# A change to a kernel

A Trainium2 kernel in Tile for eight cores. Each change is traced through the code before it is run; then its result is given, and at the end why.

## The reference

~~~python
import jax, jax.numpy as jnp
from jax import lax
import numpy as np
D_MODEL = 1024
BATCH = 1
SEQ = 1024
DEPTH = 1
N_META = 16
ROPE_THETA = 10000.0
EPS = 1e-6
BLOCK_Q = 128
MLA_HEADS = 8
MLA_Q_RANK = 256
MLA_KV_RANK = 128
MLA_NOPE_DIM = 64
MLA_ROPE_DIM = 32
MLA_QK_DIM = MLA_NOPE_DIM + MLA_ROPE_DIM
MLA_V_DIM = 64
DSA_HEADS = 8
DSA_HEAD_DIM = 64
IDX_HEADS = 8
IDX_DIM = 64
TOPK_MAX = 256
MIX_WIDTH = MLA_HEADS * MLA_V_DIM + DSA_HEADS * DSA_HEAD_DIM
IN_SIZES = (MLA_Q_RANK, MLA_KV_RANK, MLA_ROPE_DIM,
            DSA_HEADS * DSA_HEAD_DIM, DSA_HEADS * DSA_HEAD_DIM, DSA_HEADS * DSA_HEAD_DIM,
            IDX_HEADS * IDX_DIM, IDX_DIM, IDX_HEADS)
C_IN = sum(IN_SIZES)
D_FF_RAW = -(-8 * D_MODEL // 3)
D_FF = -(-D_FF_RAW // 256) * 256
kernel_name = 'hybrid_mla_dsa_meta_layer'
def rmsnorm(x, g):
    x32 = x.astype(jnp.float32)
    y = x32 * lax.rsqrt(jnp.mean(x32 * x32, axis=-1, keepdims=True) + EPS)
    return (y * g.astype(jnp.float32)).astype(x.dtype)
def rope(x, pos):
    half = x.shape[-1] // 2
    inv = jnp.power(ROPE_THETA, -jnp.arange(half, dtype=jnp.float32) / half)
    ang = pos.astype(jnp.float32)[:, None] * inv[None, :]
    cos = jnp.cos(ang)[:, None, :]
    sin = jnp.sin(ang)[:, None, :]
    x32 = x.astype(jnp.float32)
    x1, x2 = x32[..., :half], x32[..., half:]
    return jnp.concatenate([x1 * cos - x2 * sin, x2 * cos + x1 * sin], axis=-1).astype(x.dtype)
def to_blocks(a):
    b, tp = a.shape[0], a.shape[1]
    return a.reshape((b, tp // BLOCK_Q, BLOCK_Q) + a.shape[2:]).swapaxes(0, 1)
def from_blocks(a):
    a = a.swapaxes(0, 1)
    return a.reshape((a.shape[0], a.shape[1] * a.shape[2]) + a.shape[3:])
def causal_block_attention(q, k, v):
    tp = q.shape[1]
    scale = q.shape[-1] ** -0.5
    kpos = jnp.arange(tp)
    def one_block(args):
        qb, blk = args
        qpos = blk * BLOCK_Q + jnp.arange(BLOCK_Q)
        s = jnp.einsum('bqhd,bkhd->bhqk', qb, k, preferred_element_type=jnp.float32) * scale
        s = jnp.where((kpos[None, :] <= qpos[:, None])[None, None], s, -jnp.inf)
        p = jax.nn.softmax(s, axis=-1).astype(v.dtype)
        return jnp.einsum('bhqk,bkhd->bqhd', p, v)
    out = lax.map(one_block, (to_blocks(q), jnp.arange(tp // BLOCK_Q)))
    return from_blocks(out)
def indexed_sparse_attention(q, k, v, q_idx, k_idx, w_idx, topk):
    tp = q.shape[1]
    scale = q.shape[-1] ** -0.5
    idx_scale = IDX_DIM ** -0.5
    kpos = jnp.arange(tp)
    def one_block(args):
        qb, qib, wib, blk = args
        qpos = blk * BLOCK_Q + jnp.arange(BLOCK_Q)
        causal = kpos[None, :] <= qpos[:, None]
        logits = jnp.einsum('bqhd,bkd->bqhk', qib, k_idx, preferred_element_type=jnp.float32) * idx_scale
        score = jnp.einsum('bqh,bqhk->bqk', wib.astype(jnp.float32), jax.nn.relu(logits))
        score = jnp.where(causal[None], score, -jnp.inf)
        _, sel = lax.top_k(score, topk)
        valid = sel <= qpos[None, :, None]
        k_sel = jax.vmap(lambda kb, ib: kb[ib])(k, sel)
        v_sel = jax.vmap(lambda vb, ib: vb[ib])(v, sel)
        s = jnp.einsum('bqhd,bqkhd->bhqk', qb, k_sel, preferred_element_type=jnp.float32) * scale
        s = jnp.where(valid[:, None], s, -jnp.inf)
        p = jax.nn.softmax(s, axis=-1).astype(v.dtype)
        return jnp.einsum('bhqk,bqkhd->bqhd', p, v_sel)
    out = lax.map(one_block, (to_blocks(q), to_blocks(q_idx), to_blocks(w_idx), jnp.arange(tp // BLOCK_Q)))
    return from_blocks(out)
def hybrid_mixer(u, pos, topk, w_in, q_norm_g, w_uq, kv_norm_g, w_ukv, w_o):
    b, tp, _ = u.shape
    proj = u @ w_in
    splits = [int(v) for v in np.cumsum(IN_SIZES)[:-1]]
    c_q, c_kv, k_r, q_s, k_s, v_s, q_i, k_i, w_i = jnp.split(proj, splits, axis=-1)
    q = (rmsnorm(c_q, q_norm_g) @ w_uq).reshape(b, tp, MLA_HEADS, MLA_QK_DIM)
    q_mla = jnp.concatenate([q[..., :MLA_NOPE_DIM], rope(q[..., MLA_NOPE_DIM:], pos)], axis=-1)
    kv = (rmsnorm(c_kv, kv_norm_g) @ w_ukv).reshape(b, tp, MLA_HEADS, MLA_NOPE_DIM + MLA_V_DIM)
    k_rope = rope(k_r[:, :, None, :], pos)
    k_mla = jnp.concatenate([kv[..., :MLA_NOPE_DIM],
                             jnp.broadcast_to(k_rope, (b, tp, MLA_HEADS, MLA_ROPE_DIM))], axis=-1)
    v_mla = kv[..., MLA_NOPE_DIM:]
    o_mla = causal_block_attention(q_mla, k_mla, v_mla)
    q_s = rope(q_s.reshape(b, tp, DSA_HEADS, DSA_HEAD_DIM), pos)
    k_s = rope(k_s.reshape(b, tp, DSA_HEADS, DSA_HEAD_DIM), pos)
    v_s = v_s.reshape(b, tp, DSA_HEADS, DSA_HEAD_DIM)
    q_i = rope(q_i.reshape(b, tp, IDX_HEADS, IDX_DIM), pos)
    k_i = rope(k_i[:, :, None, :], pos)[:, :, 0, :]
    w_i = w_i * (IDX_HEADS ** -0.5)
    o_dsa = indexed_sparse_attention(q_s, k_s, v_s, q_i, k_i, w_i, topk)
    o = jnp.concatenate([o_mla.reshape(b, tp, MLA_HEADS * MLA_V_DIM),
                         o_dsa.reshape(b, tp, DSA_HEADS * DSA_HEAD_DIM)], axis=-1)
    return o @ w_o
def swiglu(u, w_gate, w_up, w_down):
    return (jax.nn.silu(u @ w_gate) * (u @ w_up)) @ w_down
def setup_float32(seed: int = 0) -> dict:
    key = jax.random.key(0)
    ks = jax.random.split(key, 16)
    f32 = jnp.float32
    def w(k, shape, fan_in):
        return jax.random.normal(k, shape, f32) * (fan_in ** -0.5)
    def g(k, shape):
        return 1.0 + 0.02 * jax.random.normal(k, shape, f32)
    return {
        'x': jax.random.normal(ks[0], (BATCH, SEQ, D_MODEL), f32),
        'meta_tokens': jax.random.normal(ks[1], (N_META, D_MODEL), f32),
        'attn_norm_g': g(ks[2], (DEPTH, D_MODEL)),
        'w_in': w(ks[3], (DEPTH, D_MODEL, C_IN), D_MODEL),
        'mla_q_norm_g': g(ks[4], (DEPTH, MLA_Q_RANK)),
        'w_uq': w(ks[5], (DEPTH, MLA_Q_RANK, MLA_HEADS * MLA_QK_DIM), MLA_Q_RANK),
        'mla_kv_norm_g': g(ks[6], (DEPTH, MLA_KV_RANK)),
        'w_ukv': w(ks[7], (DEPTH, MLA_KV_RANK, MLA_HEADS * (MLA_NOPE_DIM + MLA_V_DIM)), MLA_KV_RANK),
        'w_o': w(ks[8], (DEPTH, MIX_WIDTH, D_MODEL), MIX_WIDTH),
        'ffn_norm_g': g(ks[9], (DEPTH, D_MODEL)),
        'w_gate': w(ks[10], (DEPTH, D_MODEL, D_FF), D_MODEL),
        'w_up': w(ks[11], (DEPTH, D_MODEL, D_FF), D_MODEL),
        'w_down': w(ks[12], (DEPTH, D_FF, D_MODEL), D_FF),
        'final_norm_g': g(ks[13], (D_MODEL,)),
    }
def reference_float32(x, meta_tokens, attn_norm_g, w_in, mla_q_norm_g, w_uq, mla_kv_norm_g, w_ukv, w_o,
              ffn_norm_g, w_gate, w_up, w_down, final_norm_g):
    b, seq, _ = x.shape
    topk = min(TOPK_MAX, seq // 4)
    meta = jnp.broadcast_to(meta_tokens[None].astype(x.dtype), (b, N_META, D_MODEL))
    h = jnp.concatenate([meta, x], axis=1)
    t = h.shape[1]
    tp = -(-t // BLOCK_Q) * BLOCK_Q
    h = jnp.pad(h, ((0, 0), (0, tp - t), (0, 0)))
    pos = jnp.arange(tp, dtype=jnp.int32)
    for l in range(DEPTH):
        h = h + hybrid_mixer(rmsnorm(h, attn_norm_g[l]), pos, topk, w_in[l], mla_q_norm_g[l], w_uq[l],
                             mla_kv_norm_g[l], w_ukv[l], w_o[l])
        h = h + swiglu(rmsnorm(h, ffn_norm_g[l]), w_gate[l], w_up[l], w_down[l])
    h = rmsnorm(h, final_norm_g)
    return h[:, N_META:t]
_drawn_inputs = setup_float32
def setup_float32(seed=0):
    import zlib
    import numpy as np
    out = dict(_drawn_inputs(seed))
    spreads = {}
    factors = {'attn_norm_g': 5.028,
     'mla_q_norm_g': 8.0,
     'mla_kv_norm_g': 8.0,
     'ffn_norm_g': 3.887,
     'final_norm_g': 2.744}
    for name, (base, spread) in spreads.items():
        noise = np.random.default_rng([zlib.crc32(name.encode()), seed]).standard_normal(out[name].shape)
        drawn = base * np.exp(spread * noise) if base else spread * noise
        out[name] = __import__('jax').numpy.asarray(drawn.astype(out[name].dtype))
    for name, factor in factors.items():
        out[name] = (out[name] * factor).astype(out[name].dtype)
    return out
def setup_inputs():
    return {k: jnp.asarray(v).astype(jnp.bfloat16) for k, v in setup_float32(0).items()}
def reference(**inputs):
    out = reference_float32(**{k: v.astype(jnp.float32) for k, v in inputs.items()})
    return jax.tree.map(lambda v: v.astype(jnp.bfloat16), out)
~~~

## The kernel

This version passes the check below. Parts that the changes do not touch are left out, as marked.

~~~python
import ml_dtypes
import numpy as np
import concourse.bass as bass
from concourse import mybir
from concourse.libnrt import PhysicalAddress, get_dma_mask_from_physical, logical_to_physical_core_id
F32 = mybir.dt.float32
BF16 = mybir.dt.bfloat16
F16 = mybir.dt.float16
I32 = mybir.dt.int32
ALU = mybir.AluOpType
AF = mybir.ActivationFunctionType
AX = mybir.AxisListType
NEG = -1.0e30
EPS = 1e-6
NCORE = 8
NROUND = 11
def input_shard_spec():
    return {}
def _tables():
    def cs(pos, half):
        inv = np.power(np.float32(10000.0), -np.arange(half, dtype=np.float32) / np.float32(half)).astype(np.float32)
        ang = (pos.astype(np.float32)[:, None] * inv[None, :]).astype(np.float32).astype(np.float64)
        return np.cos(ang), np.sin(ang)
    def rows(pos):
        c, s = cs(pos, 32)
        c16, s16 = cs(pos, 16)
        return np.concatenate([c, c, -s, s, c16, c16, -s16, s16], axis=1)
# ... lines 28 to 37 left out
def kernel(tc, ins, outs):
    nc = tc.nc
    V, S, G, T, SY = nc.vector, nc.scalar, nc.gpsimd, nc.tensor, nc.sync
# ... lines 41 to 59 left out
    ):
        def f4(shape, dt=F32):
            return pf4.tile(shape, dt, name="f4", tag="f4")
        def f2(shape, dt=F32):
            return pf2.tile(shape, dt, name="f2", tag="f2")
        def b2(shape, dt=F16):
            return pb2.tile(shape, dt, name="b2", tag="b2")
        def W(shape):
            return pw.tile(shape, BF16, name="W", tag="W")
        def big(dt=F32, n=1024):
            return psb.tile([128, n], dt, name="big", tag="big")
        def sm(dt=F32, n=512):
            return pss.tile([128, n], dt, name="sm", tag="sm")
        def ac(dt=F32, n=512):
            return pss.tile([128, n], dt, name="ac", tag="ac")
        SYNC = mybir.DependencyInfo(mybir.DependencyClass.Sync, mybir.DependencyReason.DATA)
        def gate(dma, after):
            tc.add_manual_dep(dma.ins, after.ins.name, SYNC, reason="queue order")
        xb = cst.tile([128, 1024], BF16, name="xb")
        xmb = f2([16, 1024], BF16)
        tm = cst.tile([128, 256], F32, name="tm")
        tmm = cst.tile([128, 256], F32, name="tmm")
        eyeb = cst.tile([128, 128], BF16, name="eyeb")
        eyeh = cst.tile([128, 128], F16, name="eyeh")
        g8 = cst.tile([8, 128], BF16, name="g8")
        w_ki = wt.tile([128, 8, 72], BF16, name="w_ki")
        w_qi = W([128, 8, 512])
        gkv = cst.tile([128, 128], BF16, name="gkv")
        gq = cst.tile([128, 256], BF16, name="gq")
        w_kvr = wt.tile([128, 8, 160], BF16, name="w_kvr")
# ... lines 90 to 92 left out
        w_ukv = wt.tile([128, 1024], BF16, name="w_ukv")
        SY.dma_start(out=xb[:], in_=x.rearrange("o (i c) d -> (o c) i d", c=8)[bass.ds(pid, 1), :, :].rearrange("o i d -> (o i) d"))
        SY.dma_start(out=w_ki[:], in_=w_in[:, :, 2464:2536])
        S.dma_start(out=eyeb[:], in_=t_eyeb[:, :])
        S.dma_start(out=g8[:], in_=ins["attn_norm_g"][0].rearrange("(k p) -> k p", p=128))
        S.dma_start(out=xmb[:], in_=ins["meta_tokens"][:, :])
        warm = cst.tile([128, 1], F32, name="warm")
        mhalf = cst.tile([128, 1], F32, name="mhalf")
        V.memset(mhalf[:], -0.5)
        mone = cst.tile([128, 1], F32, name="mone")
        V.memset(mone[:], -1.0)
        two = cst.tile([128, 1], F32, name="two")
        V.memset(two[:], 2.0)
        S.activation(out=warm[:], in_=mhalf[:], func=AF.Square)
        SY.dma_start(out=tm[:], in_=t_main[bass.ds(pid, 1), :, :].rearrange("o i d -> (o i) d"))
        S.dma_start(out=eyeh[:], in_=t_eyeh[:, :])
        S.dma_start(out=tmm[:], in_=t_meta[:, :])
# ... lines 110 to 112 left out
        S.dma_start(out=gkv[:], in_=ins["mla_kv_norm_g"][0:1, :].to_broadcast([128, 128]))
        S.dma_start(out=gq[:], in_=ins["mla_q_norm_g"][0:1, :].to_broadcast([128, 256]))
        SY.dma_start(out=w_cq, in_=w_in[:, :, 0:256])
        w_ks, w_vs, w_qs = W([128, 8, 512]), W([128, 8, 512]), W([128, 8, 512])
        gf = cst.tile([128, 1024], BF16, name="gf")
        gfin = cst.tile([128, 1024], BF16, name="gfin")
        junk = wk.tile([128, 1040], BF16, name="junk")
        junk2 = wk.tile([128, 1040], BF16, name="junk2")
        def rstd(dst, ss, n, np_=128):
            V.tensor_scalar(out=dst, in0=ss, scalar1=1.0 / n, scalar2=EPS, op0=ALU.mult, op1=ALU.add)
            G.tensor_tensor(out=dst, in0=dst, in1=mhalf[0:np_, :], op=ALU.pow)
        st = cst.tile([128, 64], F32, name="st")
        stm = cst.tile([16, 16], F32, name="stm")
        uh = wk.tile([128, 8, 144], BF16, name="uh")
        ul = wk.tile([128, 8, 144], BF16, name="ul")
        uf = wk.tile([128, 8, 160], F16, name="uf")
        onesf = cst.tile([128, 128], F32, name="onesf")
        diag = cst.tile([128, 128], F32, name="diag")
        gT = cst.tile([128, 8], F32, name="gT")
        KIV = pw.tile([128, 2, 8, 256], F16, name="KIV", tag="W")
        KI, KV = KIV[:, 0], KIV[:, 1]
        KR = cst.tile([128, 8, 128], F16, name="KR")
        KS = pw.tile([128, 8, 512], F16, name="KS", tag="W")
        VS = W([128, 8, 512])
        w_o = [W([128, 4, 1024]) for _ in range(2)]
        kiM = cst.tile([128, 2, 16], F16, name="kiM")
        kvM = cst.tile([128, 256], F16, name="kvM")
        krM = cst.tile([128, 128], F16, name="krM")
        ksM = cst.tile([128, 4, 16], F16, name="ksM")
        vsM = cst.tile([128, 512], BF16, name="vsM")
        kiL = wk.tile([128, 256], F16, name="kiL")
        kvL = wk.tile([128, 256], F16, name="kvL")
        krL = wk.tile([128, 128], F16, name="krL")
        ksL = wk.tile([128, 512], F16, name="ksL")
        vsL = wk.tile([128, 512], BF16, name="vsL")
        qiT = wk.tile([128, 8, 128], F16, name="qiT", tag="qi2")
        cqT = wk.tile([128, 2, 128], F16, name="cqT")
        qT = wk.tile([128, 4, 8, 32], F16, name="qT")
        qaT = wk.tile([128, 4, 8, 32], F16, name="qaT")
        qsT = wk.tile([128, 4, 4, 2, 32], F16, name="qsT")
        wukT = wk.tile([64, 8, 128], BF16, name="wukT", tag="wk2")
        score = wk.tile([128, 1040], F32, name="score")
        mask = cst.tile([128, 1024], BF16, name="mask")
        mask4 = cst.tile([128, 1024], BF16, name="mask4")
        sel = cst.tile([128, 4, 4, 32], BF16, name="sel")
# ... lines 158 to 160 left out
        ET = mybir.EngineType
        ms = tc.manual_schedule(engines={ET.PE, ET.DVE, ET.Activation, ET.Pool})
        ms.__enter__()
        def send(slot, dst, src, pat="R p f -> S p R f", **kw):
            cc.remote_dma_broadcast_einops(dst, src, remote_sem=cc.sems[slot], repeat=pat, **kw)
            trig = cc.last_trigger
            cc.wait_inc(cc.sems[slot], 16, acquire=[dst])
            return trig
        SHUF = "R (b j) f -> S (R j) b f"
# ... lines 170 to 181 left out
        S.activation(out=junk[:, 0:1024], in_=xb[:], func=AF.Square, accum_out=st[:, 0:1])
# ... lines 183 to 190 left out
        def scaled_pe(r, n):
            V.tensor_scalar(out=diag[0:n, 0:n], in0=eyeh[0:n, 0:n], scalar1=r, scalar2=None, op0=ALU.mult)
            pr = ac()
            T.matmul(pr[:, 0:n], lhsT=onesf[0:n, :], rhs=diag[0:n, 0:n], start=True, stop=True)
            return pr
        def scaled(pr, src, n, lo):
            V.tensor_tensor(out=uf[:, :, lo:lo + n], in0=src, in1=pr[:, 0:n].unsqueeze(1).to_broadcast([128, 8, n]), op=ALU.mult)
        def proj(ps, w, lo, hi, both=False, meta=False, ks=range(8)):
            m = slice(128, 144) if meta else slice(0, 128)
            us = [uh, ul] if both else [uf]
            for k in ks:
                for j, u in enumerate(us):
                    T.matmul(ps, lhsT=u[:, k, m], rhs=w[:, k, lo:hi], start=(k == 0 and j == 0), stop=(k == 7 and j == len(us) - 1))
        def rope(out, src, nh, d, r, np_=128, tab=None, off=0, eng=None, add=None):
# ... lines 205 to 211 left out
            A = f2([128, 512])
            B = f2([128, 512])
            Av = A[0:np_, 0:nh * d].rearrange("p (n d) -> p n d", n=nh)
            Bv = B[0:np_, 0:nh * d].rearrange("p (n d) -> p n d", n=nh)
            def mul(o_, i_, t_):
                if r is None:
                    eng.tensor_tensor(out=o_, in0=i_, in1=t_, op=ALU.mult)
                else:
                    eng.scalar_tensor_tensor(out=o_, in0=i_, scalar=r, in1=t_, op0=ALU.mult, op1=ALU.mult)
# ... lines 221 to 225 left out
        def split_hl(r, np_, eng):
            d = wk2.tile([128, 4, 64], F16, name="kid")
            rb = r[0:np_, :].unsqueeze(1).to_broadcast([np_, 2, 64])
            eng.tensor_copy(d[0:np_, 0:2, :], rb)
            eng.tensor_tensor(out=d[0:np_, 2:4, :], in0=rb, in1=d[0:np_, 0:2, :], op=ALU.subtract)
            return d
        def ki_T(d, np_, dst):
            p2 = sm(F16, 1024)
            dv = d[0:np_].rearrange("p a b -> p (a b)")
            for j in range(2):
                T.transpose(p2[:, j * np_:(j + 1) * np_], dv[:, j * 128:(j + 1) * 128], eyeh[0:np_, 0:np_])
            S.copy(out=dst, in_=p2[:, 0:2 * np_])
        def kv_a(ps, np_, meta, tab, so=2):
            ss = (stm if meta else st)
            S.activation(out=junk[0:np_, 0:128], in_=ps[0:np_, 0:128], func=AF.Square, accum_out=ss[0:np_, so:so + 1])
            kr = wk2.tile([128, 32], F32, name="krs")
            S.copy(out=kr[0:np_, :], in_=ps[0:np_, 128:160])
            r = wk2.tile([128, 32], F16, name="krr")
            rstd(ss[0:np_, so + 1:so + 2], ss[0:np_, so:so + 1], 128, np_)
            rope(r[0:np_, :].unsqueeze(1), kr[0:np_, :].unsqueeze(1), 1, 32, None, np_, tab, 128, eng=G)
            return r
        def kv_b(ps, np_, meta, dr, so=2):
            ss = (stm if meta else st)
            V.scalar_tensor_tensor(out=dr[0:np_, :], in0=ps[0:np_, 0:128], scalar=ss[0:np_, so + 1:so + 2], in1=gkv[0:np_, :], op0=ALU.mult, op1=ALU.mult)
        def kv_T(r, np_, dt, dr):
            p2 = sm(F16, 1024)
            T.transpose(p2[:, 0:np_], dr[0:np_, :], eyeh[0:np_, 0:np_])
            T.transpose(p2[64:96, 128:128 + np_], r[0:np_, :], eyeh[0:np_, 0:np_])
            S.copy(out=dt[:, 0:np_], in_=p2[:, 0:np_])
            S.copy(out=dt[64:96, 128:128 + np_], in_=p2[64:96, 128:128 + np_])
        def qi_rows(pq):
            qr = f2([128, 4, 64])
            rope(qr[:], pq[:, 0:256].rearrange("p (n d) -> p n d", n=4), 4, 64, st[:, 1:2])
            qd = b2([128, 4, 128])
            S.copy(out=qd[:, :, 0:64], in_=qr[:])
            return qr, qd
        def qi_lo(qr, qd):
            V.tensor_tensor(out=qd[:, :, 64:128], in0=qr[:], in1=qd[:, :, 0:64], op=ALU.subtract)
        def qi_T(qd, hf):
            p2 = ac(F16, 1024)
            for h in range(4):
                T.transpose(p2[:, h * 128:(h + 1) * 128], qd[:, h, :], eyeh[:])
            S.copy(out=qiT[:, hf * 4:hf * 4 + 4, :].rearrange("p a b -> p (a b)"), in_=p2[:, 0:512])
# ... lines 269 to 276 left out
        S.activation(out=junkm[:], in_=xmb[:], func=AF.Square, accum_out=stm[:, 0:1])
        kir = wk2.tile([128, 64], F32, name="kir")
# ... lines 279 to 287 left out
        V.tensor_scalar(out=st[:, 8:16], in0=pki[:, 64:72], scalar1=(8 ** -0.5) * 0.125, scalar2=st[:, 1:2], op0=ALU.mult, op1=ALU.mult)
        rstd(stm[:, 1:2], stm[:, 0:1], 1024, 16)
        tmt = f2([128, 8, 16])
        V.tensor_tensor(out=tmt[:], in0=pmt[:, 0:128].rearrange("p (k c) -> p k c", k=8), in1=gT[:].unsqueeze(2).to_broadcast([128, 8, 16]), op=ALU.mult)
        V.tensor_copy(uh[:, :, 128:144], tmt[:])
        V.tensor_tensor(out=ul[:, :, 128:144], in0=tmt[:], in1=uh[:, :, 128:144], op=ALU.subtract)
        tb = cst.tile([128, 2 * NROUND + 2], F32, name="tb")
        tv = cst.tile([128, 8], F32, name="tv")
        cn = cst.tile([128, NROUND, 2], F32, name="cn")
        tw = cst.tile([128, NROUND, 2], F32, name="tw")
        tj = cst.tile([128, 2], F32, name="tj")
# ... lines 299 to 318 left out
        qi_lo(qr1, qd1)
        def KB(t, c0):
            return t[:, :, c0:c0 + 128].rearrange("p r (b j) -> p b r j", j=16)
        KIv = [KB(KI, 0), KB(KI, 128)]
        def idx_mm(h):
            pb = big()
            for half in range(2):
                for t in range(2):
                    T.matmul(pb[:, half * 512:(half + 1) * 512], lhsT=qiT[:, h, :], rhs=KIv[t][:, half * 4:half * 4 + 4], start=(t == 0), stop=(t == 1))
            return pb
        def idx_acc(h, pb):
            rl = f4([128, 1024])
            S.activation(out=rl[:], in_=pb[:], func=AF.Relu)
            if h == 0:
                V.tensor_scalar(out=score[:, 0:1024], in0=rl[:], scalar1=st[:, 8:9], scalar2=None, op0=ALU.mult)
            else:
                V.scalar_tensor_tensor(out=score[:, 0:1024], in0=rl[:], scalar=st[:, 8 + h:9 + h], in1=score[:, 0:1024], op0=ALU.mult, op1=ALU.add)
        X = {}
# ... lines 337 to 340 left out
        ffw = []
        def ff_load(n, after=None):
            for _ in range(n):
                b0, nb = groups_ff[len(ffw) // 3]
                which = len(ffw) % 3
                if which < 2:
                    t = W([128, 8, 512])
                    d = SY.dma_start(out=t[:, :, 0:nb * 128], in_=(wg_d, wu_d)[which][:, :, b0 * 128:(b0 + nb) * 128])
                else:
                    t = W([128, 4, 1024])
                    d = SY.dma_start(out=t[:, 0:nb, :], in_=wd_d[:, b0:b0 + nb, :])
                if after is not None:
                    gate(d, after)
                ffw.append(t)
        def c0():
            X["pc"] = ac()
            proj(X["pc"][:, 0:256], w_cq, 0, 256)
        def p0():
            S.activation(out=junk[:, 0:256], in_=X["pc"][:, 0:256], func=AF.Square, accum_out=st[:, 4:5])
            rstd(st[:, 5:6], st[:, 4:5], 256)
        def c1():
            X["pkv"] = sm()
            proj(X["pkv"][:, 0:160], w_kvr, 0, 160)
            qi_T(qd1, 1)
        def p1():
            X["krr"] = kv_a(X["pkv"], 128, False, tm)
            X["cqn"] = wk.tile([128, 256], F16, name="cqn")
            V.scalar_tensor_tensor(out=X["cqn"][:], in0=X["pc"][:, 0:256], scalar=st[:, 5:6], in1=gq[:], op0=ALU.mult, op1=ALU.mult)
        def c2():
            X["pki"] = ac()
            proj(X["pki"][0:16, 0:72], w_ki, 0, 72, both=True, meta=True)
            X["pkm"] = sm()
            proj(X["pkm"][0:16, 0:160], w_kvr, 0, 160, meta=True)
        def p2():
            kv_b(X["pkv"], 128, False, krL)
            X["kis"] = wk2.tile([128, 64], F32, name="kir")
            S.mul(out=X["kis"][0:16, :], in_=X["pki"][0:16, 0:64], mul=stm[:, 1:2])
            X["krm"] = kv_a(X["pkm"], 16, True, tmm)
            kr = wk2.tile([128, 64], F32, name="kirr")
            rope(kr[0:16, :].unsqueeze(1), X["kis"][0:16, :].unsqueeze(1), 1, 64, None, 16, tmm, eng=G)
            X["kdm"] = split_hl(kr, 16, G)
        def c3():
            X["pcq"] = sm(F16, 1024)
            for k in range(2):
                T.transpose(X["pcq"][:, k * 128:(k + 1) * 128], X["cqn"][:, k * 128:(k + 1) * 128], eyeh[:])
            X["puk"] = ac(BF16, 1024)
            for h in range(8):
                T.transpose(X["puk"][:, h * 128:(h + 1) * 128], w_ukv[:, h * 128:(h + 1) * 128], eyeb[:])
        def p3():
            S.copy(out=cqT[:].rearrange("p a b -> p (a b)"), in_=X["pcq"][:, 0:256])
            S.copy(out=wukT[:].rearrange("p a b -> p (a b)"), in_=X["puk"][0:64, :])
        def kv_pe(r, np_, dr):
            p2 = sm(F16, 1024)
            T.transpose(p2[:, 0:np_], dr[0:np_, :], eyeh[0:np_, 0:np_])
            T.transpose(p2[64:96, 128:128 + np_], r[0:np_, :], eyeh[0:np_, 0:np_])
            return p2
        def kv_ev(p2, np_, dt):
            S.copy(out=dt[:, 0:np_], in_=p2[:, 0:np_])
            S.copy(out=dt[64:96, 128:128 + np_], in_=p2[64:96, 128:128 + np_])
        def c4():
            X["pkt"] = kv_pe(X["krr"], 128, krL)
        def p4():
            kv_ev(X["pkt"], 128, kvL)
            send(1, KV, kvL[:])
            s_kr = send(2, KR[:], krL[:], SHUF, sizes={"b": 8})
            gate(SY.dma_start(out=w_qs[:], in_=w_in[:, :, 416:928]), s_kr)
            for i in range(2):
                gate(SY.dma_start(out=w_o[i][:], in_=ins["w_o"][0].rearrange("(k p) c -> p k c", p=128)[:, 4 * i:4 * i + 4, :]), s_kr)
            kv_b(X["pkm"], 16, True, krM)
        def c5():
            X["pu"] = []
            for mk, h0, h1 in ((sm, 0, 5), (ac, 5, 8)):
                ps = mk()
                X["pu"].append(ps)
                for k in range(2):
                    T.matmul(ps[:, 0:96 * (h1 - h0)], lhsT=cqT[:, k, :], rhs=w_uq[:, k, 96 * h0:96 * h1], start=(k == 0), stop=(k == 1))
        def p5():
            qms = [wk.tile([128, h1 - h0, 96], F16, name=f"qm{h0}") for h0, h1 in ((0, 5), (5, 8))]
            X["qm"] = [qms[0][:, h] for h in range(5)] + [qms[1][:, h] for h in range(3)]
            vs = [ps[:, 0:96 * n].rearrange("p (n d) -> p n d", n=n) for ps, n in zip(X["pu"], (5, 3))]
            for qm, v in zip(qms, vs):
                S.copy(out=qm[:, :, 0:64], in_=v[:, :, 0:64])
            for qm, v, n in zip(qms, vs, (5, 3)):
                rope(qm[:, :, 64:96], v[:, :, 64:96], n, 32, None, 128, tm, 128)
        def c6():
            ki_T(X["kdm"], 16, kiM[:].rearrange("p a b -> p (a b)"))
            kv_ev(kv_pe(X["krm"], 16, krM), 16, kvM)
# ... lines 428 to 435 left out
        def ks_a():
            X["pks"] = ac()
            proj(X["pks"][:], w_ks, 0, 512, ks=range(4))
        def ks_b():
            proj(X["pks"][:], w_ks, 0, 512, ks=range(4, 8))
            ksr = f2([128, 512])
            S.copy(out=ksr[:], in_=X["pks"][:])
            X["ksq"] = b2([128, 8, 64])
            rope(X["ksq"][:], ksr[:].rearrange("p (n d) -> p n d", n=8), 8, 64, None, eng=G)
# ... lines 445 to 451 left out
        S.mul(out=qT[0:96], in_=pq[0:96, :].rearrange("p (h g q) -> p g h q", h=8, g=4), mul=96 ** -0.5)
        rm = wk.tile([128, 8, 16], F32, name="rm")
        S.activation(out=rm[:].rearrange("p a b -> p (a b)"), in_=pm[:, 0:128], func=AF.Relu)
        V.tensor_tensor(out=rm[:], in0=rm[:], in1=st[:, 8:16].unsqueeze(2).to_broadcast([128, 8, 16]), op=ALU.mult)
        V.tensor_reduce(out=score[:, 1024:1040], in_=rm[:].rearrange("p a b -> p b a"), axis=AX.X, op=ALU.add)
# ... lines 457 to 464 left out
        for par in range(2):
            row = []
            for g in range(4):
                n = 256 * (g + 1)
                t = wk.tile([128, n + 128], BF16, name=f"P{par}{g}")
# ... lines 470 to 474 left out
        sm_t = cst.tile([128, 128], F32, name="smt")
        oT = wk.tile([128, 8, 128], BF16, name="oT", tag="qi2")
        oc = wk.tile([128, 8, 128], BF16, name="oc", tag="wk2")
        dmask = cst.tile([128, 1040], BF16, name="dmask")
        KVa, KVr = KB(KV, 0), KB(KV, 128)
        KSv = [KB(KS, 128 * a) for a in range(4)]
        def chunks(g):
            return [(0, 2 * g + 2)] if g < 2 else [(0, 4), (4, 2 * g + 2)]
        def mla_q(hg, g):
            return (t[:, g, 4 * hg:4 * hg + 4, :].rearrange("p h q -> p (h q)") for t in (qaT, qT))
        def mla_s(ps, hg, g):
            qa, qr_ = mla_q(hg, g)
            for b0, b1 in chunks(g):
                o = ps[:, 128 * b0:128 * b1]
                T.matmul(o, lhsT=qa, rhs=KVa[:, b0:b1], start=True, stop=False)
                T.matmul(o, lhsT=qr_, rhs=KVr[:, b0:b1], start=False, stop=True)
            c = slice(256 * g, 256 * g + 256)
            T.matmul(ps[:, c], lhsT=sel[:, g].rearrange("p h q -> p (h q)"), rhs=mask[:, c], start=False, stop=True, skip_group_check=True)
        def mla_m(o, hg, g):
            qa, qr_ = mla_q(hg, g)
            T.matmul(o, lhsT=qa, rhs=kvM[:, 0:16], start=True, stop=False)
            T.matmul(o, lhsT=qr_, rhs=kvM[:, 128:144], start=False, stop=True)
        def mla_pv(t):
            p, pT, nb = ac(), t["pT"], t["nb"]
            for i in range(nb):
                T.matmul(p[:, 0:128], lhsT=pT[:, i, :], rhs=KR[:, i, :] if i < nb - 1 else krM[:], start=(i == 0), stop=(i == nb - 1))
            t["pv"] = p
        def mla_od(t):
            t["od"] = wk2.tile([128, 128], BF16, name="od")
            S.mul(out=t["od"][:], in_=t["pv"][:, 0:128], mul=t["su"])
        def mla_oe(t):
            hg, g, p2 = t["hg"], t["g"], t["po"]
            S.copy(out=oc[:, 4 * hg:4 * hg + 4, 32 * g:32 * g + 32], in_=p2[:, 0:128].rearrange("p (h q) -> p h q", h=4))
        def dsa_s(ps, hg, g):
            for b0, b1 in chunks(g):
                for a in range(2):
                    o = ps[64 * a:64 * a + 64, 128 * b0:128 * b1]
                    T.matmul(o, lhsT=qsT[:, g, 2 * hg + a].rearrange("p b q -> p (b q)"), rhs=KSv[2 * hg + a][:, b0:b1], start=True, stop=False)
                    T.matmul(o, lhsT=sel[:, g, 0:2].rearrange("p h q -> p (h q)"), rhs=dmask[:, 128 * b0:128 * b1], start=False, stop=True)
        def dsa_m(o, hg, g):
            for a in range(2):
                T.matmul(o[64 * a:64 * a + 64], lhsT=qsT[:, g, 2 * hg + a].rearrange("p b q -> p (b q)"), rhs=ksM[:, 2 * hg + a, :], start=True, stop=False)
                T.matmul(o[64 * a:64 * a + 64], lhsT=sel[:, g, 0:2].rearrange("p h q -> p (h q)"), rhs=dmask[:, 1024:1040], start=False, stop=True)
        def dsa_pv(t):
            p, pT, nb, hg = ac(), t["pT"], t["nb"], t["hg"]
            for i in range(nb):
                for h in range(4):
                    hh = 4 * hg + h
                    rhs = VS[:, i, hh * 64:hh * 64 + 64] if i < nb - 1 else vsM[:, hh * 64:hh * 64 + 64]
                    T.matmul(p[32 * h:32 * h + 32, 0:64], lhsT=pT[:, i, 32 * h:32 * h + 32], rhs=rhs, start=(i == 0), stop=(i == nb - 1), tile_position=(0, 32 * h))
            t["pv"] = p
        def dsa_od(t):
            p = t["pv"]
            t["od"] = wk2.tile([128, 128], BF16, name="od")
            ov, iv = t["od"][:].rearrange("p (a b) -> p a b", a=2), p[:, 0:64].unsqueeze(1).to_broadcast([128, 2, 64])
            if t["last"]:
                V.tensor_scalar(out=ov, in0=iv, scalar1=t["su"], scalar2=None, op0=ALU.mult)
            else:
                S.mul(out=ov, in_=iv, mul=t["su"])
        def dsa_oe(t):
            hg, g, p2 = t["hg"], t["g"], t["po"]
            for b in range(2):
                iv = p2[64 * b:64 * b + 64, 0:128].rearrange("p (a b q) -> p a b q", a=2, b=2)[:, :, b, :]
                (V.tensor_copy if t["last"] else S.copy)(out=oT[64 * b:64 * b + 64, 4 + 2 * hg:6 + 2 * hg, 32 * g:32 * g + 32], in_=iv)
        tiles = []
# ... lines 540 to 546 left out
        def meta3_pe(kind):
            p9 = ac()
            m9 = X["m9"] = wk2.tile([128, 2, 16], F32, name="m9")
            for hg in range(2):
                (dsa_m if kind else mla_m)(p9[:, 16 * hg:16 * hg + 16], hg, 3)
            S.copy(out=m9[:].rearrange("p a b -> p (a b)"), in_=p9[:, 0:32])
        def meta3_v(kind):
            m9 = X["m9"]
            n2 = wk2.tile([128, 2], F32, name="n9")
            V.tensor_reduce(out=n2[:], in_=m9[:], axis=AX.X, op=ALU.max, negate=True)
            for hg in range(2):
                tiles[8 * kind + hg]["m9"] = m9[:, hg, :]
                tiles[8 * kind + hg]["n9"] = n2[:, hg:hg + 1]
        def s_S(t):
            t["ps"] = ac() if t["g"] == 0 else big()
            (dsa_s if t["kind"] else mla_s)(t["ps"], t["hg"], t["g"])
            if t["g"] < 3:
                (dsa_m if t["kind"] else mla_m)(t["ps"][:, t["n"]:t["n"] + 16], t["hg"], t["g"])
        def s_max(t):
            n = t["n"]
            if t["g"] < 3:
                V.tensor_reduce(out=t["nm"], in_=t["ps"][:, 0:n + 16], axis=AX.X, op=ALU.max, negate=True)
            else:
                V.tensor_reduce(out=t["nm"], in_=t["ps"][:], axis=AX.X, op=ALU.max, negate=True)
                V.tensor_tensor(out=t["nm"], in0=t["nm"], in1=t["n9"], op=ALU.min)
        def s_exp(t):
            n, P = t["n"], t["P"]
            if t["g"] < 3:
                S.activation(out=P[:, 0:n + 16], in_=t["ps"][:, 0:n + 16], func=AF.Exp, bias=t["nm"], accum_out=t["su"])
            else:
                S.activation(out=P[:, 0:n], in_=t["ps"][:], func=AF.Exp, bias=t["nm"], accum_out=t["su"])
                S.activation(out=P[:, n:n + 16], in_=t["m9"], func=AF.Exp, bias=t["nm"], accum_out=t["su2"])
        def s_sum(t, eng):
            if t["g"] == 3:
                eng.tensor_tensor(out=t["su"], in0=t["su"], in1=t["su2"], op=ALU.add)
            if eng is V:
                V.reciprocal(t["su"], t["su"])
            else:
                G.tensor_tensor(out=t["su"], in0=t["su"], in1=mone[:], op=ALU.pow)
        def s_T(t):
            nb = t["nb"]
            split = [nb] if nb <= 5 else [(nb + 1) // 2, nb // 2]
            t["pp"] = []
            i0 = 0
            for ns in split:
                pp = sm(BF16, 1024)
                for i in range(ns):
                    b = i0 + i
                    T.transpose(pp[:, i * 128:(i + 1) * 128], t["P"][:, b * 128:b * 128 + 128], eyeb[:])
                t["pp"].append((pp, i0, ns))
                i0 += ns
        def s_Te(t, k, eng):
            if k == 0:
                t["pT"] = wk2.tile([128, 9, 128], BF16, name="pT")
            if k < len(t["pp"]):
                pp, i0, ns = t["pp"][k]
                (S.copy if eng is S else V.tensor_copy)(out=t["pT"][:, i0:i0 + ns, :].rearrange("p a b -> p (a b)"), in_=pp[:, 0:ns * 128])
        def s_PV(t):
            (dsa_pv if t["kind"] else mla_pv)(t)
        def s_od(t):
            (dsa_od if t["kind"] else mla_od)(t)
        def s_O(t):
            t["po"] = sm(BF16, 1024)
            T.transpose(t["po"][:, 0:128], t["od"][:], eyeb[:])
        def s_oe(t):
            (dsa_oe if t["kind"] else mla_oe)(t)
        A, rA, top, thr = (st[:, c:c + 1] for c in (16, 18, 19, 28))
        s16 = wk.tile([128, 1040], F16, name="s16")
        v8 = cst.tile([128, 8], F32, name="v8")
        o8 = cst.tile([128, 8], F32, name="o8")
        def topk_begin():
            V.tensor_reduce(out=A, in_=score[:], axis=AX.X, op=ALU.max, apply_absolute_value=True)
            V.tensor_scalar(out=A, in0=A, scalar1=1.001, scalar2=1e-20, op0=ALU.mult, op1=ALU.add)
            V.reciprocal(rA, A)
            V.scalar_tensor_tensor(out=s16[:, 0:1024], in0=score[:, 0:1024], scalar=rA, in1=mask4[:], op0=ALU.mult, op1=ALU.add)
            V.tensor_scalar(out=s16[:, 1024:1040], in0=score[:, 1024:1040], scalar1=rA, scalar2=None, op0=ALU.mult)
            S.activation(out=score[:], in_=score[:], func=AF.Identity, scale=rA, bias=two[:])
        def rnd(n):
            V.tensor_scalar(out=junk[:], in0=s16[:], scalar1=tb[:, n:n + 1], scalar2=None, op0=ALU.is_ge, op1=ALU.add, accum_out=cn[:, n, 0:1])
            last_ = n == NROUND - 1
            V.tensor_scalar(out=tw[:, n, 1:2], in0=tb[:, n:n + 1], scalar1=2.0 if last_ else -(2.0 ** -(n + 1)), scalar2=None, op0=ALU.add)
            V.scalar_tensor_tensor(out=tj[:], in0=cn[:, n, :], scalar=255.5, in1=tw[:, n, :], op0=ALU.is_ge, op1=ALU.mult, accum_out=top if last_ else tb[:, n + 1:n + 2])
        def topk_finish_a():
            V.tensor_scalar(out=thr, in0=top, scalar1=-1.0, scalar2=None, op0=ALU.mult)
            X["cand"] = pf4.tile([128, 1040], F32, name="f4", tag="f4")
            V.scalar_tensor_tensor(out=X["cand"][:], in0=score[:], scalar=top, in1=score[:], op0=ALU.is_lt, op1=ALU.mult)
            S.activation(out=junk2[:], in_=score[:], func=AF.Sign, bias=thr, accum_out=tv[:, 4:5])
            G.tensor_scalar(out=tv[:, 5:6], in0=tv[:, 4:5], scalar1=-0.5, scalar2=256.0 - 520.0, op0=ALU.mult, op1=ALU.add)
            G.tensor_scalar(out=tv[:, 5:6], in0=tv[:, 5:6], scalar1=8.0, scalar2=1.0, op0=ALU.min, op1=ALU.max)
            G.tensor_scalar(out=o8[:], in0=tm[:, 240:248], scalar1=tv[:, 5:6], scalar2=None, op0=ALU.is_le)
            G.tensor_tensor(out=o8[:, 0:7], in0=o8[:, 0:7], in1=o8[:, 1:8], op=ALU.subtract)
        def topk_finish_b():
            V.max(out=v8[:], in_=X["cand"][:])
            V.scalar_tensor_tensor(out=o8[:], in0=v8[:], scalar=-1.0e29, in1=o8[:], op0=ALU.max, op1=ALU.mult, accum_out=tv[:, 6:7])
            V.tensor_scalar(out=dmask[:], in0=score[:], scalar1=tv[:, 6:7], scalar2=NEG, op0=ALU.is_lt, op1=ALU.mult)
        def meta_cols(w):
            ps = sm()
            for k in range(8):
                for q in range(4):
                    T.matmul(ps[32 * q:32 * q + 32, 0:128], lhsT=uf[:, k, 128:160], rhs=w[:, k, 128 * q:128 * q + 128], start=(k == 0), stop=(k == 7), tile_position=(0, 32 * q))
            return ps
        def qs_proj():
            pqs = ac()
            proj(pqs[:], w_qs, 0, 512)
            qsr = f2([128, 512])
            S.copy(out=qsr[:], in_=pqs[:])
            X["qsq"] = b2([128, 8, 64])
            rope(X["qsq"][:], qsr[:].rearrange("p (n d) -> p n d", n=8), 8, 64, None, eng=G)
        def vs_fin(ps):
            S.copy(out=vsL[:], in_=ps[:])
            s_vs = send(4, VS[:], vsL[:], SHUF, sizes={"b": 8})
            gate(SY.dma_start(out=gf[:], in_=ins["ffn_norm_g"][0:1, :].to_broadcast([128, 1024])), s_vs)
            gate(SY.dma_start(out=gfin[:], in_=ins["final_norm_g"].rearrange("(o d) -> o d", o=1).to_broadcast([128, 1024])), s_vs)
            ff_load(3, s_vs)
        def ks_T():
            pk = ac(F16, 1024)
            rv = X["ksq"][:].rearrange("p (a b) d -> p a (b d)", a=4)
            for a in range(4):
                T.transpose(pk[:, a * 128:(a + 1) * 128], rv[:, a, :], eyeh[:])
            S.copy(out=ksL[:], in_=pk[:, 0:512])
            send(3, KS[:], ksL[:])
        def ks_meta():
            pmk = meta_cols(w_ks)
            ksmr = f2([128, 128])
            X["ksmq"] = wk2.tile([128, 2, 64], F16, name="ksmq")
            S.copy(out=ksmr[:], in_=pmk[:, 0:128])
            rope(X["ksmq"][:], ksmr[:].rearrange("p (n d) -> p n d", n=2), 2, 64, None, 128, tmm, eng=G)
        def vs_meta():
            pmv = meta_cols(w_vs)
            for q in range(4):
                S.copy(out=vsM[0:16, 128 * q:128 * q + 128], in_=pmv[32 * q:32 * q + 16, 0:128])
        def qs_T():
            pqT = ac(F16, 1024)
            qv = X["qsq"][:].rearrange("p (a b) d -> p a (b d)", a=4)
            for a in range(4):
                T.transpose(pqT[:, a * 128:(a + 1) * 128], qv[:, a, :], eyeh[:])
            pv = pqT[:, 0:512].rearrange("p (a g q) -> p g a q", a=4, g=4)
            S.mul(out=qsT[0:64, :, :, 0, :], in_=pv[0:64], mul=0.125)
            S.mul(out=qsT[64:128, :, :, 1, :], in_=pv[64:128], mul=0.125)
            pkT = sm(F16, 1024)
            T.transpose(pkT[:, 0:128], X["ksmq"][:].rearrange("p a b -> p (a b)"), eyeh[:])
            S.copy(out=ksM[:], in_=pkT[:, 0:128].rearrange("p (a x) -> p a x", x=32)[:, :, 0:16])
        def mla_up():
            po = ac()
            for a in range(4):
                for b in range(2):
                    h = 2 * a + b
                    T.matmul(po[64 * b:64 * b + 64, a * 128:(a + 1) * 128], lhsT=w_ukv[:, h * 128 + 64:h * 128 + 128], rhs=oc[:, h, :], start=True, stop=True)
            S.copy(out=oT[:, 0:4, :].rearrange("p a b -> p (a b)"), in_=po[:])
        hg = b2([128, 1024], BF16)
        hgT = b2([128, 8, 128], BF16)
        acc = []
        def add_x(half):
            acc.append(big())
            T.matmul(acc[half][:, 0:512], lhsT=eyeb[:], rhs=xb[:, half * 512:half * 512 + 512], start=True, stop=False)
        def out_proj(half, ks):
            for k in ks:
                T.matmul(acc[half][:, 0:512], lhsT=oT[:, k, :], rhs=w_o[k // 4][:, k % 4, half * 512:half * 512 + 512], start=False, stop=(k == 7))
        def acc_sq(half, so):
            S.activation(out=junk[:, half * 512:half * 512 + 512], in_=acc[half][:, 0:512], func=AF.Square, accum_out=st[:, so + half:so + half + 1])
            if half == 0:
                V.tensor_scalar(out=st[:, so:so + 1], in0=st[:, so:so + 1], scalar1=1.0 / 1024, scalar2=EPS, op0=ALU.mult, op1=ALU.add)
            else:
                V.scalar_tensor_tensor(out=st[:, so:so + 1], in0=st[:, so + 1:so + 2], scalar=1.0 / 1024, in1=st[:, so:so + 1], op0=ALU.mult, op1=ALU.add)
                G.tensor_tensor(out=st[:, so:so + 1], in0=st[:, so:so + 1], in1=mhalf[:], op=ALU.pow)
        def half_proj(fin, w):
            ps = []
            def a():
                ps.append(ac())
                proj(ps[0][:], w, 0, 512, ks=range(4))
            def b():
                proj(ps[0][:], w, 0, 512, ks=range(4, 8))
                fin(ps[0])
            return a, b
        vs_a, vs_b = half_proj(vs_fin, w_vs)
        fill = {0: [ks_meta, vs_a], 1: [vs_b, vs_meta], 2: [qs_T], 11: [mla_up],
                12: [lambda: add_x(0), lambda: out_proj(0, [0])], 13: [lambda: out_proj(0, [1, 2, 3])],
                14: [lambda: add_x(1), lambda: out_proj(1, [0, 1])], 15: [lambda: out_proj(1, [2, 3])]}
        seq = [tiles[k] for k in (0, 1, 2, 3, 4, 5, 8, 6, 9, 7, 10, 11, 12, 13, 14, 15)]
        ahead = {5: [7, 8], 6: [], 7: [9, 10], 8: [], 9: [11]}
        rounds = {0: [4, 5, 6], 1: [7, 8, 9], 2: [10]}
        topk_begin()
        s_S(seq[0])
        meta3_pe(0)
        s_S(seq[1])
        rnd(0)
        meta3_v(0)
        s_max(seq[0])
        s_exp(seq[0])
        rnd(1)
# ... lines 737 to 741 left out
        for i, t in enumerate(seq):
            ns = rounds.get(i, [])
            s_T(t)
            for n in ns[0:1]:
                rnd(n)
            s_Te(t, 0, V if i >= 5 else S)
            s_Te(t, 1, V if t["kind"] else S)
            if i == 4:
                meta3_pe(1)
                meta3_v(1)
            s_sum(t, G if 2 <= i < 6 else V)
            for n in ns[1:2]:
                rnd(n)
            nxt = [seq[k] for k in ahead.get(i, [i + 2]) if k < 16]
            for u in nxt:
                s_S(u)
            if i + 1 < 16:
                s_exp(seq[i + 1])
            if i:
                s_O(seq[i - 1])
                s_oe(seq[i - 1])
            s_PV(t)
            s_od(t)
            if i == 3:
                topk_finish_b()
            for u in nxt:
                s_max(u)
            for n in ns[2:]:
                rnd(n)
            for f in fill.get(i, []):
                f()
            if i == 0:
                G.tensor_tensor(out=score[:, 0:1024], in0=score[:, 0:1024], in1=mask[:], op=ALU.add)
            if i == 2:
                topk_finish_a()
        out_proj(0, [4, 5])
        out_proj(1, [4, 5])
        s_O(tiles[15])
        s_oe(tiles[15])
        cc_cm.__exit__(None, None, None)
        def rows_T(half):
            p2 = sm(BF16, 1024)
            for k in range(4):
                T.transpose(p2[:, k * 128:(k + 1) * 128], hg[:, half * 512 + k * 128:half * 512 + (k + 1) * 128], eyeb[:])
            (V.tensor_copy if half else S.copy)(out=hgT[:, 4 * half:4 * half + 4, :].rearrange("p a b -> p (a b)"), in_=p2[:, 0:512])
        for half in range(2):
            out_proj(half, [6, 7])
            c = slice(half * 512, half * 512 + 512)
            V.tensor_tensor(out=hg[:, c], in0=acc[half][:, 0:512], in1=gf[:, c], op=ALU.mult)
        S.activation(out=warm[:], in_=tiles[15]["su"], func=AF.Silu)
        rows_T(0)
        rows_T(1)
        acc_sq(0, 20)
        acc_sq(1, 20)
        V.tensor_scalar(out=diag[:], in0=eyeh[:], scalar1=st[:, 20:21], scalar2=None, op0=ALU.mult)
        Rb = f2([128, 128])
        mT = cst.tile([128, 22, 128], BF16, name="mT")
        pgu = {}
        def ff_gu(i):
            b0, nb = groups_ff[i]
            if len(ffw) < 3 * i + 3:
                ff_load(3 * i + 3 - len(ffw))
            pgu[i] = (sm(), ac())
            for b in range(nb):
                for ps_, w in zip(pgu[i], ffw[3 * i:3 * i + 2]):
                    for k in range(8):
                        T.matmul(ps_[:, b * 128:(b + 1) * 128], lhsT=w[:, k, b * 128:(b + 1) * 128], rhs=hgT[:, k, :], start=(k == 0), stop=(k == 7))
        def ff_act(i):
            b0, nb = groups_ff[i]
            pg, pu = pgu.pop(i)
            n = nb * 128
            v = lambda t: t[:, 0:n].rearrange("p (b q) -> p b q", b=nb)
            rb = Rb[:].unsqueeze(1).to_broadcast([128, nb, 128])
            sg = f2([128, 512])
            su = f2([128, 512])
            V.tensor_tensor(out=v(sg), in0=v(pg), in1=rb, op=ALU.mult)
            V.tensor_tensor(out=v(su), in0=v(pu), in1=rb, op=ALU.mult)
            S.activation(out=sg[:, 0:n], in_=sg[:, 0:n], func=AF.Silu)
            V.tensor_tensor(out=mT[:, b0:b0 + nb, :].rearrange("p a b -> p (a b)"), in0=su[:, 0:n], in1=sg[:, 0:n], op=ALU.mult)
        def ff_down(i, halves=range(2)):
            b0, nb = groups_ff[i]
            for half in halves:
                c = slice(half * 512, half * 512 + 512)
                for b in range(nb):
                    T.matmul(acc[half][:, 0:512], lhsT=mT[:, b0 + b, :], rhs=ffw[3 * i + 2][:, b, c], start=False, stop=(b0 + b == 21), skip_group_check=True)
        ff_gu(0)
        pr = ac()
        T.matmul(pr[:, 0:128], lhsT=onesf[:], rhs=diag[:], start=True, stop=True)
        S.copy(out=Rb[:], in_=pr[:, 0:128])
        ff_act(0)
        for i in range(1, 6):
# ... lines 833 to 836 left out
        pieces = [(0, 256), (256, 640), (640, 1024)]
        every = [W([128, 7, c1 - c0]) for c0, c1 in pieces]
        for e in every:
            G.memset(e[:], 0.0)
        yo = b2([128, 1024], BF16)
        y = f2([128, 512])
        for half in range(2):
            ff_down(4, [half])
            ff_down(5, [half])
            acc_sq(half, 24)
            if half == 0:
                V.tensor_tensor(out=y[:], in0=acc[0][:, 0:512], in1=gfin[:, 0:512], op=ALU.mult)
        S.mul(out=yo[:, 0:512], in_=y[:], mul=st[:, 24:25])
        V.scalar_tensor_tensor(out=yo[:, 512:1024], in0=acc[1][:, 0:512], scalar=st[:, 24:25], in1=gfin[:, 512:1024], op0=ALU.mult, op1=ALU.mult)
        o_v = outs[0][0].rearrange("(i r) d -> i r d", r=8)
        SY.dma_start(out=o_v[:, 0, :], in_=yo[:])
        ms.__exit__(None, None, None)
        with tc.collective(replica_groups=groups, shared_outs=[e[:] for e in every], sems=3) as c2:
            for arm in tc.SwitchCoreId([ET.Pool], n=128):
# ... lines 856 to 859 left out
                if rank == 0:
                    c2.wait_entry_barrier(synchronizes=[])
                for i, (c0, c1) in enumerate(pieces):
                    if rank:
                        c2.remote_dma(every[i][:, rank - 1, :], yo[:, c0:c1], remote_sem=c2.sems[i], pid=to.pnc, routing_id=to.rid, dma_engine_mask=masks[rank])
                    else:
                        c2.wait_inc(c2.sems[i], sum(m.bit_count() for m in masks[1:]), acquire=[every[i][:]])
            for i, (c0, c1) in enumerate(pieces):
                SY.dma_start(out=o_v[:, 1:8, c0:c1], in_=every[i][:])
~~~

## The check

Each version is built for the chip and then run in the instruction-level simulator with its race detector on. The run must end, and the outputs must be finite and agree with the reference within bounds. A version can fail by a data race, a semaphore race, a deadlock, NaN or inf, wrong values, a read of memory that it has not written, or a refusal by the build. The simulator fills memory that was never written with NaN and refuses most reads of bytes that still belong to an earlier tile. Tile gives a tile its slot at its first write; tiles of one tag take their slots in the order in which the code first writes them, while other ready work may be reordered; a deadlock over slots is found when the kernel is built.

## Change 1, to the kernel above

~~~diff
--- before.py
+++ after.py
@@ -694,6 +694,7 @@
                     T.matmul(po[64 * b:64 * b + 64, a * 128:(a + 1) * 128], lhsT=w_ukv[:, h * 128 + 64:h * 128 + 128], rhs=oc[:, h, :], start=True, stop=True)
             S.copy(out=oT[:, 0:4, :].rearrange("p a b -> p (a b)"), in_=po[:])
         hg = b2([128, 1024], BF16)
+        hgq = [hg[:, 256 * q:256 * q + 256] for q in range(4)]
         hgT = b2([128, 8, 128], BF16)
         acc = []
         def add_x(half):
@@ -719,9 +720,10 @@
                 fin(ps[0])
             return a, b
         vs_a, vs_b = half_proj(vs_fin, w_vs)
-        fill = {0: [ks_meta, vs_a], 1: [vs_b, vs_meta], 2: [qs_T], 11: [mla_up],
-                12: [lambda: add_x(0), lambda: out_proj(0, [0])], 13: [lambda: out_proj(0, [1, 2, 3])],
-                14: [lambda: add_x(1), lambda: out_proj(1, [0, 1])], 15: [lambda: out_proj(1, [2, 3])]}
+        fill = {0: [ks_meta, vs_a], 1: [vs_b, vs_meta], 2: [qs_T], 10: [mla_up],
+                12: [lambda: add_x(0), lambda: out_proj(0, [0])], 13: [lambda: out_proj(0, [1, 2])],
+                14: [lambda: out_proj(1, [0, 1])], 15: [lambda: out_proj(0, [4, 5]), lambda: out_proj(1, [4, 5])]}
+        mid = {14: [lambda: out_proj(0, [3]), lambda: add_x(1)], 15: [lambda: out_proj(1, [2, 3])]}
         seq = [tiles[k] for k in (0, 1, 2, 3, 4, 5, 8, 6, 9, 7, 10, 11, 12, 13, 14, 15)]
         ahead = {5: [7, 8], 6: [], 7: [9, 10], 8: [], 9: [11]}
         rounds = {0: [4, 5, 6], 1: [7, 8, 9], 2: [10]}
@@ -752,6 +754,8 @@
             s_sum(t, G if 2 <= i < 6 else V)
             for n in ns[1:2]:
                 rnd(n)
+            for f in mid.get(i, []):
+                f()
             nxt = [seq[k] for k in ahead.get(i, [i + 2]) if k < 16]
             for u in nxt:
                 s_S(u)
@@ -774,23 +778,20 @@
                 G.tensor_tensor(out=score[:, 0:1024], in0=score[:, 0:1024], in1=mask[:], op=ALU.add)
             if i == 2:
                 topk_finish_a()
-        out_proj(0, [4, 5])
-        out_proj(1, [4, 5])
         s_O(tiles[15])
         s_oe(tiles[15])
         cc_cm.__exit__(None, None, None)
-        def rows_T(half):
-            p2 = sm(BF16, 1024)
-            for k in range(4):
-                T.transpose(p2[:, k * 128:(k + 1) * 128], hg[:, half * 512 + k * 128:half * 512 + (k + 1) * 128], eyeb[:])
-            (V.tensor_copy if half else S.copy)(out=hgT[:, 4 * half:4 * half + 4, :].rearrange("p a b -> p (a b)"), in_=p2[:, 0:512])
         for half in range(2):
             out_proj(half, [6, 7])
-            c = slice(half * 512, half * 512 + 512)
-            V.tensor_tensor(out=hg[:, c], in0=acc[half][:, 0:512], in1=gf[:, c], op=ALU.mult)
-        S.activation(out=warm[:], in_=tiles[15]["su"], func=AF.Silu)
-        rows_T(0)
-        rows_T(1)
+        for qr in range(4):
+            half, c0 = qr // 2, qr % 2 * 256
+            V.tensor_tensor(out=hgq[qr], in0=acc[half][:, c0:c0 + 256], in1=gf[:, qr * 256:qr * 256 + 256], op=ALU.mult)
+            p2 = (sm if qr % 2 else ac)(BF16, 1024)
+            for k in range(2):
+                T.transpose(p2[:, k * 128:(k + 1) * 128], hgq[qr][:, k * 128:(k + 1) * 128], eyeb[:])
+            S.copy(out=hgT[:, 2 * qr:2 * qr + 2, :].rearrange("p a b -> p (a b)"), in_=p2[:, 0:256])
+            if qr == 0:
+                S.activation(out=warm[:], in_=tiles[15]["su"], func=AF.Silu)
         acc_sq(0, 20)
         acc_sq(1, 20)
         V.tensor_scalar(out=diag[:], in0=eyeh[:], scalar1=st[:, 20:21], scalar2=None, op0=ALU.mult)
@@ -802,10 +803,11 @@
             if len(ffw) < 3 * i + 3:
                 ff_load(3 * i + 3 - len(ffw))
             pgu[i] = (sm(), ac())
-            for b in range(nb):
-                for ps_, w in zip(pgu[i], ffw[3 * i:3 * i + 2]):
-                    for k in range(8):
-                        T.matmul(ps_[:, b * 128:(b + 1) * 128], lhsT=w[:, k, b * 128:(b + 1) * 128], rhs=hgT[:, k, :], start=(k == 0), stop=(k == 7))
+            for ks in ([(0, 1), (2, 3), (4, 5), (6, 7)] if i == 0 else [range(8)]):
+                for b in range(nb):
+                    for ps_, w in zip(pgu[i], ffw[3 * i:3 * i + 2]):
+                        for k in ks:
+                            T.matmul(ps_[:, b * 128:(b + 1) * 128], lhsT=w[:, k, b * 128:(b + 1) * 128], rhs=hgT[:, k, :], start=(k == 0), stop=(k == 7), skip_group_check=True)
         def ff_act(i):
             b0, nb = groups_ff[i]
             pg, pu = pgu.pop(i)
~~~

### Trace

1. The hunks, in diff order.
 - `hgq`: four 256-column views of the `b2` tile `hg`. No new tile.
 - `fill`/`mid`: `mla_up` moves from trip 11 to trip 10. The `out_proj` and `add_x` pieces are redistributed. `mid` is new. These touch `acc` (tag `big`), `oT`, `oc`, and `po` (tag `ac`).
 - Loop: the `mid` calls run after `s_sum` and before the `s_S` look-ahead.
 - Tail: the two `out_proj(.., [4, 5])` calls and `rows_T` go. A quarter loop `qr` in 0..3 writes `hgq[qr]`, transposes two blocks into an `ac` or `sm` bank, and copies them to `hgT`. The Silu warm-up now runs after quarter 0.
 - `ff_gu`: for `i == 0` the k loop is cut into pairs and placed outside the b loop, and the matmuls get `skip_group_check=True`. It touches one `sm` bank and one `ac` bank.

2. `hgq`: is anything read under the new name before it is written? `hgq[qr]` covers columns 256·qr to 256·qr+255 of `hg`. Its only writer is `V.tensor_tensor(out=hgq[qr], ...)`, and its only readers are the two transposes that follow in the same trip. The four trips cover columns 0..1023, and no other line uses `hg`. Closed.

3. `mla_up` on trip 10: are all of `oc`'s columns written by then? It reads `oc[:, h, :]` for h = 0..7, which the MLA tiles 0..7 write through `mla_oe`. In `seq`, tile 7 stands at index 9, the last MLA tile. On trip i, `s_oe(seq[i - 1])` runs, so trip 10 runs `s_oe(seq[9])` before `for f in fill.get(i, [])`. All eight tiles are evacuated. `po` is an `ac` tile released by the `S.copy` right behind it, which needs only that matmul group. Closed.

4. Is every k of `out_proj` added exactly once, after the start and after its `oT` rows exist?
 - Half 0: `add_x(0)` then [0] on trip 12, [1, 2] on trip 13, [3] in mid 14, [4, 5] in fill 15, [6, 7] in the tail.
 - Half 1: `add_x(1)` in mid 14, [0, 1] in fill 14, [2, 3] in mid 15, [4, 5] in fill 15, [6, 7] in the tail.
 - Each list is 0..7 once. `add_x` carries `start=True` and goes first in its bank. The halves are separate tiles, hence separate banks.
 - Rows 0..3 of `oT` come from `mla_up` on trip 10.
 - Rows 4 and 5 come from DSA tiles with hg = 0. Tile numbering is left out, but `tiles[8 * kind + hg]` fixes hg for the first pair, and the removed code could read rows 4 and 5 before `s_oe(tiles[15])`, so only tile 15 of the DSA set may be missing. Tile 14 is `seq[14]`, evacuated by `s_oe(seq[14])` on trip 15 before fill 15. Closed.

5. Can `add_x(1)` in mid 14 wait for a `big` slot that cannot be freed? `ahead.get(14, [16])` is filtered by `k < 16`, so trips 14 and 15 issue no `s_S`. Thus `add_x(1)` is still behind the last score tile in write order, as before. If its slot belongs to a score tile, the releasing reader is at latest `s_exp(seq[15])`, issued on ScalarE in the same trip. That exp needs `s_S` and `s_max` of trip 13. ScalarE work ahead of it in trip 14 does not need TensorE work behind `add_x(1)`: both `s_Te` calls go to VectorE there (`i >= 5`, kind 1). No cycle appears.

6. Quarter loop: are the `hgT` index and the engines legal? For qr = 0, half 0, c0 = 0, `hgT[:, 0:2]`; qr = 1, c0 = 256, `hgT[:, 2:4]`; qr = 3, half 1, c0 = 256, `hgT[:, 6:8]`. VectorE takes one PSUM input (`acc`) and one SBUF input (`gf`), which the Trainium skill's PSUM page allows. Each transpose writes 128 bf16 columns with unit step, from column 0 or 128, so word pairs are aligned. `p2` alternates `ac` and `sm`, each released by its `S.copy`. The Silu warm-up reads `tiles[15]["su"]`, already written. Closed.

7. `ff_gu(0)`: how many blocks does group 0 hold? `groups_ff` is left out. `mT` has 22 blocks, `ff_act` views `nb * 128` columns of a 512-column tile, so nb is at most 4. The printed tail ends with `ff_down(5, ...)` and `stop=(b0 + b == 21)`, and the loop is `range(1, 6)`, so there are six groups. Five groups of 4 hold only 20, so every group, the first included, has nb of at least 2.

8. Run the new loops with nb = 4 on the gate bank. `sm()` is `[128, 512]` F32, exactly 2 KiB, one bank; blocks b = 0..3 sit at columns 0, 128, 256, 384 of it, on all 128 partitions.
 - ks = (0, 1), b = 0: k = 0 has `start=True`, which clears the bits and overwrites columns 0..127; k = 1 adds. The columns hold terms 0+1.
 - b = 1: k = 0 again has `start=True`. The Trainium skill's PSUM page states that a first matmul clears the written bits of the whole 2 KiB bank on the quadrants written, not just of its own columns. Bits of columns 0..127 are now clear; their data stays.
 - b = 2 and b = 3 do the same. After this pass only columns 384..511 have bits set.
 - ks = (2, 3), b = 0: k = 2 has `start=False` and meets clear bits, so it overwrites. Terms 0+1 are lost; k = 3 then adds.
 - b = 1 and b = 2 lose theirs likewise; b = 3 adds correctly.
 - ks = (4, 5) and (6, 7): all bits are set, every block adds. Blocks 0..2 end as terms 2..7, and block 3 as 0..7.

9. Does some line rescue this? In the old order each block ran k = 0..7 before the next block's start, so a cleared bit no longer mattered; groups 1..5 keep that order through `[range(8)]`. In group 0 nothing prefills the bank, and `start=(k == 0)` is true for every b. The up projection, in the `ac` bank, follows the same sequence. `skip_group_check=True` only sets aside the group check; it does not alter the bits. With nb = 2 or 3 the same holds for all blocks but the last.

10. Size of the damage. Each affected gate and up value misses 256 of 1024 contraction terms, about half its RMS in error. With nb = 4, three of 22 blocks enter `ff_act(0)`, `mT` and `ff_down` wrong, on all rows and cores. No later line restores them. The values are finite partial sums, so no NaN follows; the smallest case, nb = 2, still spoils one block of 128 hidden units.

11. Weighing. Steps 2 to 6 close without a race, an unwritten read or a slot cycle. Step 8 is certain on every schedule, because it follows from TensorE's own issue order within one bank, and the skill says such a clear raises no error, only wrong numbers. The forecast is that the run ends with finite outputs that differ from the reference beyond bounds.

Verdict before the run: it gives wrong values (chance of passing: 3 in 100).

### Result

The version gave wrong values.

~~~text
AssertionError: relative error 2.065122e-01 > 2e-2
assert 0.20651215218610103 < 0.02
~~~

## Trying a fix

Step 8 of the trace found this fault: in group 0, `start=(k == 0)` of each later block clears the whole bank's written bits, so pair (2, 3) overwrites the earlier blocks' terms. The relative error 2.065122e-01 against 2e-2 is that loss. A repair needs one start per bank, on its first matmul.

~~~diff
--- before.py
+++ after.py
@@ -808,5 +808,5 @@
                     for ps_, w in zip(pgu[i], ffw[3 * i:3 * i + 2]):
                         for k in ks:
-                            T.matmul(ps_[:, b * 128:(b + 1) * 128], lhsT=w[:, k, b * 128:(b + 1) * 128], rhs=hgT[:, k, :], start=(k == 0), stop=(k == 7), skip_group_check=True)
+                            T.matmul(ps_[:, b * 128:(b + 1) * 128], lhsT=w[:, k, b * 128:(b + 1) * 128], rhs=hgT[:, k, :], start=(k == 0 and (i > 0 or b == 0)), stop=(k == 7), skip_group_check=True)
         def ff_act(i):
             b0, nb = groups_ff[i]
~~~

In group 0 only block 0's k = 0 clears each bank. The other blocks' k = 0 meets clear bits on disjoint columns and overwrites; every later k adds, so all eight terms survive. Groups 1 to 5 keep a start per block, in the order that was sound. The risk is a simulator rule about a block opened without a start, which `skip_group_check=True` already covers, or a second fault in the moved projections that the error hid. A pass is likely. Chance of passing: 91 in 100.

The patched version passed the check.

The run confirms that one `start` per bank in group 0 brings the values within bounds; it does not test the moved `mla_up` and `out_proj` calls or the quarter loop alone, and the patched version was not run on a chip. The patch cures the fault and gives up nothing of the change: the pairwise k order stays. One start per bank is not the only repair: running k = 0..7 of a block before the next block's start would also be sound, but would take back the pairwise order. The printed code shows no other place to mend: `meta_cols` and `dsa_pv` interleave groups in different quadrants, and the halves of `acc` lie in separate banks.

## Why change 1 failed

The deciding rule is from the Trainium skill's PSUM page: a starting matmul clears the written bits, not the data, of the whole 2 KiB bank on the quadrants it writes. The kernel before the change had the same `start=(k == 0)`, but ran k = 0..7 of a block before the next block's start, so nothing accumulated into the cleared block afterwards. A chip would be harmed too, since the rule was measured on trn2 and raises no error.

The trace in hindsight. Step 8 decided it, with step 9 showing why `skip_group_check=True` rescues nothing; both hold. `groups_ff` is left out; step 7's bound of at least two blocks (22 less five groups of at most 4) follows from printed lines, and the four-block case of step 8 is an assumed example. The wrong values settle the doubt whether the loss exceeds the bound. The moved `mla_up` and `out_proj` calls and the quarter loop also stand in the patched version, which passed.

To carry over. When a loop reorder leaves several accumulation groups open in one PSUM bank, check that no matmul with `start` is issued in that bank and quadrant while another group there still has terms to add. For groups on disjoint columns, a `start` on only the first matmul issued there is enough. A skipped group check does not change the written bits.
